# A change to a kernel

A Trainium2 kernel in raw Bass. Each change is traced through the code before it is run; then its result is given, and at the end why.

## The inputs

From the reference program:

~~~python
D_MODEL = 1024
BATCH = 1
SEQ = 512
DEPTH = 1
N_META = 16
SSM_WIDTH = D_MODEL // 2
SSM_GROUP = 16
SSM_GROUPS = SSM_WIDTH // SSM_GROUP
SSM_STATE = 64
MLSTM_WIDTH = D_MODEL // 2
MLSTM_HEADS = 4
MLSTM_HEAD_DIM = MLSTM_WIDTH // MLSTM_HEADS
MLSTM_CHUNK = 64
QK_CONV = 4
FFN_DIM = 2816
FFN_CONV = 3
NORM_EPS = 1e-6
PAD_LOG_INPUT_GATE = -1e4
IN_WIDTHS = (SSM_WIDTH, MLSTM_WIDTH, MLSTM_WIDTH, MLSTM_WIDTH, MLSTM_WIDTH, MLSTM_HEADS, MLSTM_HEADS, D_MODEL, D_MODEL)
IN_SPLITS = tuple(int(s) for s in np.cumsum(IN_WIDTHS)[:-1])
N_IN = int(sum(IN_WIDTHS))
HEAD_DIM = 64
N_HEADS = D_MODEL // HEAD_DIM
N_MOBA = N_HEADS // 4
N_FOX = (N_HEADS - N_MOBA) // 2
N_DIL = N_HEADS - N_MOBA - N_FOX
N_ALIBI = N_MOBA + N_DIL
MOBA_BLOCK = 256
MOBA_TOPK = 3
MOBA_QCHUNK = 32
FOX_QBLOCK = 128
DIL_PAIRS = ((128, 1), (512, 4), (2048, 16))
DIL_BLOCK = 128
D_FF = 4 * D_MODEL
QKV_COLS = 3 * D_MODEL
FOX_GATE_COLS = N_FOX * HEAD_DIM
W_MOBA = N_MOBA * HEAD_DIM
EPS = 1e-6
def setup_inputs(seed=0):
    out = dict(first_inputs(seed))
    for name, value in second_inputs(seed + 1).items():
        if name != "x":
            out[name + "_2"] = value
    return out
def setup_inputs(seed=0):
    import zlib
    import numpy as np
    out = dict(_drawn_inputs(seed))
    spreads = {}
    factors = {'g_mix_post': 3.292,
     'ssm_lambda_re': 8.0,
     'b_qk_conv': 4.444,
     'g_head_norm': 3.896,
     'g_ffn_pre': 3.214,
     'g_ffn_post': 4.757,
     'b_ffn_conv': 4.746,
     'attn_norm_2': 5.109,
     'b_forget_2': 3.489,
     'q_gain_2': 8.0,
     'k_gain_2': 8.0,
     'out_gain_2': 6.346,
     'mlp_norm_2': 4.356}
    for name, (base, spread) in spreads.items():
        noise = np.random.default_rng([zlib.crc32(name.encode()), seed]).standard_normal(out[name].shape)
        drawn = base * np.exp(spread * noise) if base else spread * noise
        out[name] = __import__('jax').numpy.asarray(drawn.astype(out[name].dtype))
    for name, factor in factors.items():
        out[name] = (out[name] * factor).astype(out[name].dtype)
    return out
~~~

## The kernel

This version passes the check below. Parts that the changes do not touch are left out, as marked.

~~~python
import math
from contextlib import contextmanager
import concourse.bass as bass
import numpy as np
from concourse import mybir
P = 128
D_MODEL = 1024
KT = D_MODEL // P
SEQ, META = 512, 16
T1 = SEQ + META
HALF = T1 // 2
SSM_W, SSM_GROUP, SSM_STATE = 512, 16, 64
PAIRS = SSM_W // SSM_GROUP // 2
CT = SSM_W // P
STEP = 4
CHUNKS = T1 // STEP
SEG = CHUNKS // 2
HEADS1 = 4
FFN_TILES = 2816 // P
HEADS2, HD = 16, 64
N_MOBA, N_FOX = 4, 6
EPS = 1e-6
NEG = -1e30
LOOK = 2
RING = 4
PRE, POST = (0, 2, 4, 5), (1, 3)
# ... lines 27 to 32 stand in the diff
VT_AFTER, VT_BANK = 15, (6, 6, 4, 6)
CONV_LAG = 5
U_U, U_GATES, U_Q, U_K, U_V, U_O, U_GA = 0, 4, 5, 9, 13, 17, 21
U_GLU = U_GA + 16
U_MERGE = U_GLU + 2
U_OUT = U_MERGE + KT
U_FFN = U_OUT + KT
FFN_CHUNKS = (8, 8, 6)
U_V2 = U_FFN + 2 * FFN_TILES + 3 * KT
# ... lines 42 to 48 left out
_COLS = [("g_mix_pre", 8), ("g_mix_post", 8), ("g_ffn_pre", 8), ("g_ffn_post", 8), ("b_qk", 8), ("w_qk", 32),
         ("g_head", 4), ("ssm_d", 4), ("attn_norm", 8), ("mlp_norm", 8), ("out_gain", 8), ("q_gain", 8),
         ("k_gain", 8), ("ffn_conv", 4 * FFN_TILES), ("lam_re", PAIRS), ("lam_im", PAIRS), ("log_dt", PAIRS),
# ... lines 52 to 65 left out
    def do(self, ins, sem=None):
        sem = sem or self.steps
        ins.then_inc(sem, 1)
        self.n[sem.name] = self.n.get(sem.name, 0) + 1
        self.last = (sem, self.value(sem))
    def fence(self):
        if self.last is not None:
            self.eng.wait_ge(*self.last)
    @contextmanager
    def loop(self, trips, per_trip):
        before = dict(self.n)
# ... lines 77 to 81 left out
        for sem, k in per_trip.items():
# ... lines 83 to 90 left out
def build(nc, w_units, x_t, cols_in, consts_in, sel_in, ssm_b_in, ssm_c_in, alibi_in, dil_in, out):
# ... lines 92 to 94 left out
    def fixed(name, shape, dt=fp32):
        t = nc.alloc_sbuf_tensor_at(name, [P] + shape, dt, offset=place[0])
        place[0] += (4 * math.prod(shape) + 31) // 32 * 32
        return t
    def region(size):
        at = place[0]
        place[0] += size
        return at
    def at(name, shape, where, dt=fp32):
        return nc.alloc_sbuf_tensor_at(name, [P] + shape, dt, offset=where)
# ... lines 105 to 115 left out
    consts = fixed("consts", [5, P])
    ident, ones, blk64, mask_st, mask_qk = (consts[:, j, :] for j in range(5))
    sel = fixed("sel", [4, P])
    cols = fixed("cols", [N_COLS])
    small = fixed("small", [500])
# ... lines 121 to 123 left out
    R = region(16 * T1 * 4 + 3 * 4 * T1 * 4)
# ... lines 125 to 130 left out
    b_t = [at(f"b_tmp{j}", [PAIRS * 32], Z2 + 2048 * j) for j in range(4)]
    b_raw = at("b_raw", [2, PAIRS * 32], Z2 + 8512)
# ... lines 133 to 135 left out
    ysum = at("y_sum", [KT, T1], Z2)
    u = at("u", [CT, 4, CHUNKS], Zu)
    ya = at("y_a", [CT, T1], Zu)
    Wm = at("w_mlstm", [1360], Zu)
    num = at("num", [T1], Zu + 5440)
    b_pow = [at("b_pow0", [2, PAIRS * 32], Zv), at("b_pow1", [2, PAIRS * 32], Zv + 4096),
             at("b_pow2", [2, PAIRS * 32], Z2 + 12608), at("b_pow3", [2, PAIRS * 32], Z2 + 8512)]
    vs = at("v_tok", [5, 512], Zv)
    eye32 = at("eye32", [32], Zv + 8192)
# ... lines 145 to 150 stand in the diff
    c_t = [at(f"c_tmp{j}", [PAIRS * 32], R + 49536 + 2048 * j) for j in range(4)]
    G = at("gates", [2 * KT, T1], R)
    og = at("o_gate", [HEADS1, T1], R + 16 * T1 * 4)
    yahi = at("ya_hi", [CT, T1], R + 20 * T1 * 4, f32r)
    yalo = at("ya_lo", [CT, T1], R + 24 * T1 * 4, f32r)
    fahi = at("ffn_hi", [KT, SEQ], R, f32r)
    falo = at("ffn_lo", [KT, SEQ], R + 16384, f32r)
    gp = [at(f"gate_pad{j}", [T1 + 2], R + 32768 + 2144 * j) for j in range(2)]
    cg = [at(f"gate_conv{j}", [SEQ], R + 37056 + 2048 * j) for j in range(2)]
    tup = [at(f"up{j}", [SEQ], R + 41152 + 2048 * j) for j in range(2)]
    ctmp = at("conv_tmp", [SEQ], R + 45312)
    V = at("v2_tok", [4, D_MODEL], R)
    sgf = at("fox_gate", [3, SEQ], R + 16384)
    qa = [at(f"q_aug{j}", [2, SEQ], R + 22528 + 8192 * j) for j in range(2)]
    ka = [at(f"k_aug{j}", [2, SEQ], R + 22528 + 4096 + 8192 * j) for j in range(2)]
    qr = [at(f"qk_raw{j}", [SEQ], R + 38912 + 2048 * j) for j in range(2)]
    Pb = [at(f"probs{j}", [3, SEQ], R + 43008 + 6144 * j) for j in range(2)]
    vT2 = [at(f"v2T{j}", [SEQ], R + 43008 + 2048 * j) for j in range(2)]
    qtmp = at("qk_tmp", [SEQ], R + 55296)
# ... lines 170 to 175 left out
    mahi = at("mlp_hi", [KT, SEQ], R, f32r)
    malo = at("mlp_lo", [KT, SEQ], R + 16384, f32r)
    rl = [at(f"relu{j}", [SEQ], R + 32768 + 2048 * j) for j in range(2)]
    r2 = [at(f"relu_sq{j}", [SEQ], R + 36864 + 2048 * j) for j in range(2)]
    ot = [at(f"out_tile{j}", [SEQ], R + 40960 + 2048 * j) for j in range(2)]
    PS = nc.alloc_psum_tensor("ps", [P, 8, 512], fp32)
    sems = {}
    def sem(name):
        if name not in sems:
            sems[name] = nc.alloc_semaphore(name)
        return sems[name]
# ... lines 187 to 189 left out
    act_steps, dve_steps, pool_steps = sem("act_steps"), sem("dve_steps"), sem("pool_steps")
    SLOTS = ("t", "f", "s", "c", "e1", "e2", "th", "k", "ca", "rho", "dt", "phi", "cm1", "sphi", "den", "em1", "cphi",
             "r", "nr", "ni", "r2", "p2r", "p2i", "ar", "r4", "zr", "zi", "p4r", "p4i")
    def sm(name):
        j = PAIRS * SLOTS.index("ni" if name == "ai" else name)
        return small[:, j:j + PAIRS]
    r2c = small[:, 0:20]
    nm, rsum, rinv = (small[:, 32 + 8 * j:40 + 8 * j] for j in range(3))
    gms, gy, gtmp = (small[:, 64 + 16 * j:76 + 16 * j] for j in range(3))
    def col(name, j=0, n=1, p0=0, p1=P):
        return cols[p0:p1, COL[name] + j:COL[name] + j + n]
    def pair(slot):
        return PS[:, 2 * slot:2 * slot + 2, 0:HALF]
    def two(t):
        return t.rearrange("p (a b) -> p a b", a=2)
    def f32(t):
        return t.bitcast(fp32)
    S_OFF = [0, 528, 928, 1200, 1344]
    S_LEN = [T1 - P * j for j in range(5)]
    QB = [(0, 0), (2, 0), (0, 128), (1, 0)]
    block = nc.Block()
    with block as block:
# ... lines 212 to 220 stand in the diff
                             if not isinstance(r, int) else w_units[r + s]).then_inc(raw_in[j], 16)
            trips = (UNITS - RING) // RING
            with sp.Fori(0, trips) as i:
                for j in range(RING):
                    load(RING + j, i * RING, j)
            for n in range(RING + trips * RING, UNITS):
                load(n, 0, n % RING)
            for m in range(KT):
                sp.wait_ge(sem("out_ready"), m + 1)
                sp.dma_start(out[:, m * SEQ:(m + 1) * SEQ], ot[m % 2][:, :]).then_inc(sem(f"out_done{m % 2}"), 16)
            for j in range(2):
                sp.wait_ge(sem(f"out_done{j}"), 16 * KT // 2)
        @block.scalar
        def _(act):
# ... lines 235 to 243 left out
            def squares(norm, src, first_wait):
                for m in range(KT):
# ... lines 246 to 249 left out
                    else:
                        if m >= 3:
                            act.wait_ge(sem("sq_added"), 6 * POST.index(norm) + m - 2)
                        A.do(dn.activation(sq[m % 2][:, 0:src(m).shape[-1]], src(m), ACT.Square), sem("sq_ready"))
            def tile_square(norm, m, src):
                if m == 0 and norm:
                    act.wait_ge(sem("rs_ready"), norm)
                if m >= 2:
                    act.wait_ge(sem("tile_summed"), (KT - 1) * PRE.index(norm) + m - 1)
                A.do(dn.activation(sq[m % 2][:, 0:src.shape[-1]], src, ACT.Square), sem("tile_sq"))
# ... lines 260 to 289 stand in the diff
                A.do(dn.activation(acc[0:4, :], acc[0:4, :], ACT.Identity, bias=col("b_f", 0, 1, 0, 4)), sem("gate_z"))
                act.wait_ge(sem("gate_abs"), 1)
                A.do(dn.activation(sq[1][0:4, :], sq[1][0:4, :], ACT.Exp))
                A.fence()
                A.do(dn.activation(sq[1][0:4, :], sq[1][0:4, :], ACT.Ln, bias=1.0), sem("gate_ln"))
            def chunk_tokens(t):
                act.wait_ge(evacuated, t + 1)
                for g in range(4):
                    for s in range(STEP):
                        A.do(dn.activation(u[32 * s:32 * s + 32, t, g, :], sq[t % 2][32 * g:32 * g + 32, s:T1:STEP], ACT.Copy),
                             sem("u_ready") if g == 3 and s == STEP - 1 else None)
            def conv_taps(m):
# ... lines 302 to 308 left out
                A.do(dn.activation(cv[m % 2][:, :], src, ACT.Identity, bias=col("b_qk", m), scale=col("w_qk", 24 + m)))
                for k in range(1, 4):
                    if k == 3:
                        act.wait_ge(sem("tap_added"), 3 * m + 1)
                    A.do(dn.activation(sq[k % 2][:, 0:T1 - k], src[:, 0:T1 - k], ACT.Identity,
                                       scale=col("w_qk", 8 * (3 - k) + m)), sem("tap_ready"))
            def mlstm_weights(h):
# ... lines 316 to 320 left out
                A.do(dn.activation(two(sq[1][:, :]), PS[:, 6:8, 0:HALF], ACT.Exp, scale=-2.0), sem("bc_done"))
# ... lines 322 to 340 left out
                A.do(dn.activation(two(acc[:, :]), PS[:, 6:8, 0:HALF], ACT.Square), sem("densq_ready"))
                A.do(dn.activation(two(num[:, :]), PS[:, 4:6, 0:HALF], ACT.Copy))
                A.do(dn.activation(two(sq[0][:, :]), PS[:, 4:6, 0:HALF], ACT.Square), sem("numsq_ready"))
            def mlstm_out(h):
                act.wait_ge(sem("z_ready"), h + 1)
                A.do(dn.activation(sq[1][:, :], acc[:, :], ACT.Abs_reciprocal_sqrt), sem("sd_ready"))
                act.wait_ge(sem("yb_pre"), h + 1)
                A.do(dn.activation(ybhi[:, h, :], num[:, :], ACT.Copy), sem("yb_hi"))
            for n in range(U_GLU):
# ... lines 350 to 355 stand in the diff
                    gate_rows()
                if n in B_AFTER:
                    ri = B_AFTER.index(n)
                    for s in range(STEP):
# ... lines 360 to 365 stand in the diff
                                               PS[32 * g:32 * g + 32, 4 + s, :].rearrange("p (a b) -> p a b", a=CT),
                                               ACT.Copy), sem("bt_copied") if g == 3 else None)
                if 0 <= n - U_Q - CONV_LAG <= 2 * HEADS1:
                    m = n - U_Q - CONV_LAG
                    if m < 2 * HEADS1:
                        conv_taps(m)
                    if m:
                        act.wait_ge(sem("tap_added"), 3 * m)
                        A.do(dn.activation(qk[:, m - 1, :], cv[(m - 1) % 2][:, :], ACT.Silu), sem("qk_ready"))
# ... lines 375 to 378 left out
                if n == K_AFTER:
                    act.wait_ge(sem("kz"), 1)
                    act.wait_ge(sem("k_mm"), 1)
                    for s in range(STEP):
                        for g in range(4):
                            k = 32 * (STEP - s)
# ... lines 385 to 387 left out
                if n in Y_AFTER:
                    t = Y_AFTER.index(n)
                    act.wait_ge(sem("y_mm"), t + 1)
                    for g in range(4):
                        for s in range(STEP):
                            c0 = CHUNKS * (g % 2)
                            A.do(dn.activation(ya[32 * g:32 * g + 32, t, s:T1:STEP],
                                               PS[32 * s:32 * s + 32, 4 + g // 2, c0:c0 + CHUNKS], ACT.Gelu_apprx_tanh),
                                 sem("ya_ready") if g == 3 and s == STEP - 1 else None)
# ... lines 397 to 430 left out
            act.dma_start(x[:, :, :], x_t.rearrange("p (a b) -> p a b", a=KT)).then_inc(sem("x_again"), 16)
# ... lines 432 to 437 left out
            A.do(dn.activation(small[:, 481:482], small[:, 490:491], ACT.Abs_reciprocal_sqrt))
# ... lines 439 to 443 left out
            for m in range(KT):
                act.wait_ge(sem("x1_ready"), m + 1)
                A.do(dn.activation(hhi[:, m, :], x[:, m, :], ACT.Identity, scale=col("g_ffn_pre", m)), sem("h2_hi"))
                tile_square(2, m, x[:, m, :])
# ... lines 448 to 461 left out
            for tiles in FFN_CHUNKS:
# ... lines 463 to 470 left out
                if f0 == FFN_TILES:
                    A.fence()
                    A.do(dn.activation(small[:, 481:482], small[:, 490:491], ACT.Abs_reciprocal_sqrt))
# ... lines 474 to 480 left out
            for m in range(KT):
                act.wait_ge(sem("x2_ready"), m + 1)
                A.do(dn.activation(hhi[:, m, 0:SEQ], x[:, m, META:T1], ACT.Identity, scale=col("attn_norm", m)), sem("h3_hi"))
                tile_square(4, m, x[:, m, META:T1])
# ... lines 485 to 500 left out
            A.do(dn.activation(fox[0][0:N_FOX, :], fox[0][0:N_FOX, :], ACT.Identity,
                               bias=col("b_forget", 0, 1, 0, N_FOX)), sem("fox_z"))
# ... lines 503 to 511 left out
            def qk_rsqrt(i, w):
                act.wait_ge(sem("qms_ready"), 2 * i + w + 1)
                A.do(dn.activation((acc, rows)[w][:, 0:SEQ], sq[w][:, 0:SEQ], ACT.Abs_reciprocal_sqrt), sem("qrs_ready"))
# ... lines 515 to 538 left out
            def group_rsqrt(n, g0, g1):
                act.wait_ge(sem("gms_ready"), n)
                A.do(dn.activation(gy[:, 4 * g0:4 * g1], gms[:, 4 * g0:4 * g1], ACT.Abs_reciprocal_sqrt), sem("grs_ready"))
# ... lines 542 to 570 left out
            for m in range(KT):
# ... lines 572 to 575 left out
                else:
                    A.do(dn.activation(hhi[:, m, 0:SEQ], PS[:, 2 + m % 6, :], ACT.Identity, scale=col("out_gain", m)),
# ... lines 578 to 580 left out
            for m in range(KT):
# ... lines 582 to 584 left out
                A.do(dn.activation(hhi[:, m, 0:SEQ], x[:, m, META:T1], ACT.Identity, scale=col("mlp_norm", m)), sem("h4_hi"))
                tile_square(5, m, x[:, m, META:T1])
# ... lines 587 to 613 left out
        def _(dve):
            Dv = Order(dve, dve_steps)
            v = nc.vector
            M, A_, S_ = ALU.mult, ALU.add, ALU.subtract
# ... lines 618 to 622 left out
            def tt(o, a, b, op, s=None):
                Dv.do(v.tensor_tensor(o, a, b, op), s)
            def ts(o, a, s1, s2, op0, op1=None, s=None):
                if op1 is None:
                    Dv.do(v.tensor_scalar(o, a, s1, None, op0), s)
                else:
                    Dv.do(v.tensor_scalar(o, a, s1, s2, op0, op1), s)
            def stt(o, a, sc, b, op0, op1, s=None):
                Dv.do(v.scalar_tensor_tensor(out=o, in0=a, scalar=sc, in1=b, op0=op0, op1=op1), s)
            def rstd(norm, n):
# ... lines 633 to 636 left out
                ts(shape(rs), sums, 1.0 / D_MODEL, EPS, M, A_, sem("ms_ready"))
# ... lines 638 to 640 left out
            def newton(ms, y, tmp, dst, s=None):
                stt(tmp, y, -0.5, y, M, M)
                Dv.fence()
                tt(tmp, tmp, ms, M)
                Dv.fence()
                stt(dst, tmp, 1.5, y, A_, M, s)
            def seq(*ops):
                for op in ops:
                    Dv.fence()
# ... lines 650 to 678 stand in the diff
                tt(sm("cm1"), sm("s"), sm("s"), M)
                stt(sm("sphi"), sm("s"), 2.0, sm("c"), M, M)
                tt(sm("den"), lr, lr, M)
                tt(sm("e1"), li, li, M)
                seq(lambda: Dv.do(v.reciprocal(sm("e2"), sm("e2"))))
                ts(sm("cm1"), sm("cm1"), -2.0, None, M)
                tt(sm("den"), sm("den"), sm("e1"), A_)
            def discretise_2():
                seq(lambda: stt(sm("em1"), sm("th"), 2.0, sm("e2"), M, M))
                ts(sm("cphi"), sm("cm1"), 1.0, None, A_)
                Dv.do(v.reciprocal(sm("den"), sm("den")))
                seq(lambda: ts(sm("r"), sm("em1"), 1.0, None, A_))
                tt(sm("nr"), sm("em1"), sm("cphi"), M)
                seq(lambda: tt(sm("nr"), sm("nr"), sm("cm1"), A_))
                tt(sm("ni"), sm("r"), sm("sphi"), M)
                tt(sm("r2"), sm("r"), sm("r"), M)
                tt(sm("p2r"), sm("sphi"), sm("sphi"), M)
                tt(sm("e1"), sm("cphi"), sm("cphi"), M)
                stt(sm("p2i"), sm("sphi"), 2.0, sm("cphi"), M, M)
            def discretise_3():
                seq(lambda: ts(sm("ar"), sm("nr"), 1.0, None, A_))
                tt(sm("p2r"), sm("e1"), sm("p2r"), S_)
                tt(sm("r4"), sm("r2"), sm("r2"), M)
                tt(sm("e2"), sm("nr"), lr, M)
                tt(sm("th"), sm("ni"), li, M)
                tt(sm("s"), sm("ni"), lr, M)
                tt(sm("c"), sm("nr"), li, M)
                seq(lambda: tt(sm("zr"), sm("e2"), sm("th"), A_))
                tt(sm("zi"), sm("s"), sm("c"), S_)
                Dv.fence()
                tt(sm("e1"), sm("p2r"), sm("p2r"), M)
                tt(sm("e2"), sm("p2i"), sm("p2i"), M)
                stt(sm("p4i"), sm("p2r"), 2.0, sm("p2i"), M, M)
                seq(lambda: tt(sm("zr"), sm("zr"), sm("den"), M))
                tt(sm("zi"), sm("zi"), sm("den"), M)
                tt(sm("p4r"), sm("e1"), sm("e2"), S_, sem("lam_dve"))
            for m in range(KT):
                dve.wait_ge(sem("h1_hi"), m + 1)
# ... lines 717 to 730 stand in the diff
            for t in range(CT):
                ts(dmat[:, t, :], eye32[:, :], col("ssm_d", t), 0.0, M, A_, sem("d_ready"))
            def wide(name):
                return sm(name).unsqueeze(2).to_broadcast([P, PAIRS, 32])
            def b_step(j):
                if j == 0:
                    dve.wait_ge(sem("ssm_b_in"), 16)
                src = b_raw if j == 0 else b_pow[j - 1]
                cr, ci = (wide("zr"), wide("zi")) if j == 0 else (wide("ar"), wide("ai"))
                sr, si = (src[:, k, :].rearrange("p (a b) -> p a b", b=32) for k in range(2))
                t3 = [t[:, :].rearrange("p (a b) -> p a b", b=32) for t in b_t]
                Dv.fence()
                tt(t3[0], sr, cr, M)
                tt(t3[1], si, ci, M)
                tt(t3[2], sr, ci, M)
                tt(t3[3], si, cr, M)
                Dv.fence()
                tt(b_pow[j][:, 0, :], b_t[0][:, :], b_t[1][:, :], S_)
                tt(b_pow[j][:, 1, :], b_t[2][:, :], b_t[3][:, :], A_, sem("b_ready"))
            def gate_rows():
                lf, ii = sq[1][0:4, :], sq[0][0:4, :]
                dve.wait_ge(sem("gate_z"), 1)
                stt(sq[1][0:4, :], acc[0:4, :], -1.0, acc[0:4, :], M, ALU.min, sem("gate_abs"))
                ts(ii, ii, col("b_i", 0, 1, 0, 4), None, A_)
                dve.wait_ge(sem("gate_ln"), 1)
                Dv.fence()
                stt(lf, acc[0:4, :], 0.0, lf, ALU.min, S_)
# ... lines 758 to 760 left out
                tt(ii, ii, acc[0:4, :], S_)
# ... lines 762 to 766 left out
                ts(lf, lf, 0.0, None, ALU.max)
                Dv.fence()
                tt(rows[0:4, :], acc[0:4, :], lf, S_)
# ... lines 770 to 772 left out
            def rotate(t, sg):
                m0, m1, m2, m3 = (t_[:, :, :] for t_ in rot)
                pr, pi = (ph[:, k, 4 * t:4 * t + 4, :] for k in range(2))
# ... lines 776 to 778 left out
                if sg == 0:
                    dve.wait_ge(sem("e_mm"), t + 1)
                    if t == 0:
                        dve.wait_ge(sem("ssm_tables"), 2)
# ... lines 783 to 787 left out
                tt(m0, er, pr, M)
                tt(m1, ei, pi, M)
                tt(m2, ei, pr, M)
                tt(m3, er, pi, M, sem("e_used") if sg else None)
                Dv.fence()
                tt(m0, m0, m1, A_)
                tt(m2, m2, m3, S_)
# ... lines 795 to 801 left out
                tt(m1, m0, pr, M)
                tt(m3, m2, pi, M)
                Dv.fence()
                tt(X[:, 0, :, 1 + c0:1 + c0 + SEG], m1, m3, S_)
                Dv.fence()
                tt(m1, m0, pi, M)
                tt(m3, m2, pr, M)
                Dv.fence()
                tt(X[:, 1, :, 1 + c0:1 + c0 + SEG], m1, m3, A_, sem("x_ready") if sg else None)
            def mlstm_probs(h):
# ... lines 812 to 814 left out
                stt(two(Wm[:, 0:T1]), PS[:, 6:8, 0:HALF], sc, two(Wm[:, 0:T1]), M, M)
                for j, (bank, c) in {1: (5, 0), 2: (4, 0), 3: (4, 272), 4: (4, 416)}.items():
                    k = min(P, S_LEN[j])
                    w = Wm[0:k, S_OFF[j]:S_OFF[j] + S_LEN[j]]
                    stt(w, PS[0:k, bank, c:c + S_LEN[j]], sc, w, M, M, sem("p_ready") if j == 4 else None)
            def mlstm_den(h):
# ... lines 821 to 824 left out
                ts(acc[:, :], acc[:, :], EPS, 1e-36, M, A_)
            def mlstm_out(h):
                dve.wait_ge(sem("ss_mm"), h + 1)
                Dv.fence()
                stt(two(acc[:, :]), PS[:, 4:6, 0:HALF], 1.0 / P, two(acc[:, :]), M, A_, sem("z_ready"))
# ... lines 830 to 836 left out
                stt(num[:, :], num[:, :], col("g_head", h), og[:, h, :], M, M, sem("yb_pre"))
                dve.wait_ge(sem("yb_hi"), h + 1)
                tt(yblo[:, h, :], num[:, :], f32(ybhi[:, h, :]), S_, sem("yb_lo"))
            for n in range(U_GLU):
                if n - 1 in E_AFTER:
                    rotate(E_AFTER.index(n - 1), 1)
# ... lines 843 to 856 left out
                    tt(two(qk[:, n - U_Q, :]), pair(s), two(rs[:, :]), M, evacuated)
                elif n < U_O:
                    j = n - U_V
                    if j == 2:
                        Dv.fence()
                    if j == 3:
                        dve.wait_ge(sem("vt_mm"), 1)
                    tt(two(vT[j][:, :]), pair(s), two(rs[:, :]), M, evacuated)
                elif n < U_GA:
# ... lines 866 to 873 stand in the diff
                    rotate(E_AFTER.index(n), 0)
                if U_O <= n < U_GA:
                    j = n - U_O
                    dve.wait_ge(sem("ya_hi"), j + 1)
                    tt(yalo[:, j, :], ya[:, j, :], f32(yahi[:, j, :]), S_, sem("ya_lo"))
                if n >= U_GA - 1:
                    h, k = divmod(n - (U_GA - 1), 4)
                    if h < HEADS1:
                        (lambda h: None, mlstm_probs, mlstm_den, mlstm_out)[k](h)
# ... lines 883 to 892 left out
            for m in range(CT):
                dve.wait_ge(sem("ya2_hi"), m + 1)
                tt(yalo[:, m, :], ya[:, m, :], f32(yahi[:, m, :]), S_, sem("ya2_lo"))
# ... lines 896 to 899 left out
            with Dv.loop(2, {lo_ready: 4, evacuated: 4, sem("mg_pre"): 4, sem("mg_lo"): 4, dve_steps: 4}) as i:
                for j in range(4):
# ... lines 902 to 911 left out
                    tt(hlo[one].rearrange("p a b -> p (a b)"), sq[j % 2][:, :],
                       f32(hhi[one].rearrange("p a b -> p (a b)")), S_, sem("mg_lo"))
# ... lines 914 to 919 left out
            def residual(norm, gain, n, c0, ready, hi, lo, pre):
                rstd(norm, n)
                for m in range(KT + 1):
                    if m < KT:
# ... lines 924 to 926 left out
                        else:
                            dve.wait_ge(sem("y_scaled"), (KT - OWN_SCALED) * POST.index(norm) + m - OWN_SCALED + 1)
                        stt(x[:, m, c0:T1], ysum[:, m, 0:n], col(gain, m), x[:, m, c0:T1], M, A_, sem(ready))
                    if m:
                        dve.wait_ge(sem(hi), m)
                        stt(hlo[:, m - 1, 0:n], x[:, m - 1, c0:T1], col(pre, m - 1), f32(hhi[:, m - 1, 0:n]), M, S_, sem(lo))
# ... lines 933 to 940 left out
            def ffn_lo(f, rf, fl, rfl):
                dve.wait_ge(sem("fa_hi"), rf + (f + 1))
                pick = (slice(None), slice(fl, fl + 1) if isinstance(rfl, int) else bass.ds(rfl + fl, 1), slice(None))
                tt(falo[pick].rearrange("p a b -> p (a b)"), tup[f % 2][:, :],
                   f32(fahi[pick].rearrange("p a b -> p (a b)")), S_, sem("fa_lo"))
# ... lines 946 to 964 left out
            for c, tiles in enumerate(FFN_CHUNKS):
# ... lines 966 to 999 left out
            stt(fl_, fz, -1.0, fz, M, ALU.min, sem("fox_abs"))
            dve.wait_ge(sem("fox_ln"), 1)
            stt(fl_, fz, 0.0, fl_, ALU.min, S_)
# ... lines 1003 to 1005 left out
            ts(fz, fz, -1.0, None, M, None, sem("fox_ready"))
# ... lines 1007 to 1017 left out
            def qk_ms(i, w):
                n = U_QK2 + 2 * i + w
                dve.wait_ge(sem("qstat_mm"), 2 * i + w + 1)
                ts(sq[w][:, 0:SEQ], PS[:, n % 2, :], (1.0, 1.0 / HD)[w], (HD * EPS, EPS)[w], M, A_, sem("qms_ready"))
            def qk_norm(i, w):
# ... lines 1023 to 1029 left out
                for hh in range(2):
                    a = slice(64 * hh, 64 * hh + 64)
                    g = cols[a, COL[("q_gain", "k_gain")[w]] + i:COL[("q_gain", "k_gain")[w]] + i + 1]
                    stt(dst[0:64, hh, :], qr[w][a, :], g, sq[w][a, 0:SEQ], M, M, sem("aug_ready"))
# ... lines 1034 to 1043 left out
            def weigh(i, hh):
# ... lines 1045 to 1047 left out
                for t in range(4):
# ... lines 1049 to 1051 left out
                    Dv.do(v.tensor_tensor_reduce(out=Pb[hh][:, bank, c:c + w], in0=Pb[hh][:, bank, c:c + w],
                                                 in1=dil[:, 1, P * (3 - t):SEQ], scale=1.0, scalar=0.0, op0=M, op1=A_,
# ... lines 1054 to 1058 left out
            def attn_out(i, hh):
# ... lines 1060 to 1062 left out
                Dv.do(v.reciprocal(rinv[:, 4 * hh:4 * hh + 4], rsum[:, 4 * hh:4 * hh + 4]))
# ... lines 1064 to 1067 left out
            def group_ms(g0, g1):
                dve.wait_ge(sem("group_sq"), 4 * g1)
                for g in range(g0, g1):
                    a, b = GROUPS[g]
                    c = gms[:, 4 * g:4 * g + 4]
                    ts(c, c, 1.0 / (b - a), EPS, M, A_, sem("gms_ready"))
# ... lines 1074 to 1119 left out
            for t in range(4):
                ts(yq[:, t, a:b], yq[:, t, a:b], gms[:, 8 + t:9 + t], 0.0, M, A_, sem("dil_scaled"))
            for m in range(KT):
                dve.wait_ge(sem("yt_mm"), m + 1)
                src = PS[:, 2 + m % 6, :]
                if m in FOX_TILES:
                    dve.wait_ge(sem("sgf_ready"), 3)
                    stt(qr[m % 2][:, :], src, col("out_gain", m), sgf[:, m - FOX_TILES[0], :], M, M, sem("yfox_pre"))
                    dve.wait_ge(sem("y2_hi"), m + 1)
                    tt(hlo[:, m, 0:SEQ], qr[m % 2][:, :], f32(hhi[:, m, 0:SEQ]), S_, sem("y2_lo"))
                else:
                    dve.wait_ge(sem("y2_hi"), m + 1)
                    stt(hlo[:, m, 0:SEQ], src, col("out_gain", m), f32(hhi[:, m, 0:SEQ]), M, S_, sem("y2_lo"))
# ... lines 1133 to 1137 left out
            for m in range(KT):
                dve.wait_ge(sem("h4_hi"), m + 1)
                stt(hlo[:, m, 0:SEQ], x[:, m, META:T1], col("mlp_norm", m), f32(hhi[:, m, 0:SEQ]), M, S_, sem("h4_lo"))
            def mlp_up(s, r, f, rf, fl):
# ... lines 1142 to 1146 left out
                stt(r2[p][:, :], PS[:, s % 2, :], 0.0, rl[p][:, :], ALU.max, M, evacuated)
                dve.wait_ge(sem("ma_hi"), rf + (f + 1))
                tt(malo[:, fl, :], r2[p][:, :], f32(mahi[:, fl, :]), S_, sem("ma_lo"))
# ... lines 1150 to 1182 left out
        def _(pool):
            Po = Order(pool, pool_steps)
            g = nc.gpsimd
            g_ts = g.tensor_scalar
            M, A_, S_ = ALU.mult, ALU.add, ALU.subtract
            def tt(o, a, b, op, s=None):
                Po.do(g.tensor_tensor(o, a, b, op), s)
            def post_norm(norm, n):
                for m in range(1, KT - 1):
                    pool.wait_ge(sem("sq_ready"), KT * POST.index(norm) + m + 1)
                    Po.fence()
                    tt(acc[:, 0:n], acc[:, 0:n], sq[m % 2][:, 0:n], A_, sem("sq_added"))
# ... lines 1195 to 1200 stand in the diff
            Po.do(g.tensor_copy(pi[:, :, 0:1], sm("p4i").unsqueeze(2)))
            m = 1
            while m < SEG:
                k = min(m, SEG - m)
                br, bi = (q[:, :, m - 1:m].to_broadcast([P, PAIRS, k]) for q in (pr, pi))
                t4 = [t[:, 0:PAIRS * k].rearrange("p (a b) -> p a b", a=PAIRS) for t in c_t]
                Po.fence()
                tt(t4[0], pr[:, :, 0:k], br, M)
                tt(t4[1], pi[:, :, 0:k], bi, M)
                tt(t4[2], pr[:, :, 0:k], bi, M)
                tt(t4[3], pi[:, :, 0:k], br, M)
                Po.fence()
# ... lines 1213 to 1221 stand in the diff
                t3 = [t[:, :].rearrange("p (a b) -> p a b", b=32) for t in c_t]
                Po.fence()
                tt(t3[0], cr, wr, M)
                tt(t3[1], cn, wi, M)
                tt(t3[2], cn, wr, M)
                tt(t3[3], cr, wi, M)
                Po.fence()
                tt(c_pow[:, 0, :, j + 1, :], t3[0], t3[1], A_)
                tt(c_pow[:, 1, :, j + 1, :], t3[2], t3[3], S_, sem("ssm_tables") if j == STEP - 1 else None)
            pool.wait_ge(sem("bt_mm"), 2 * STEP)
            Po.do(g.memset(kblk[:, :, :, :], 0.0), sem("kz"))
            for m in range(2 * HEADS1):
                for k in range(1, 4):
                    pool.wait_ge(sem("tap_ready"), 3 * m + k)
                    Po.fence()
                    tt(cv[m % 2][:, k:T1], cv[m % 2][:, k:T1], sq[k % 2][:, 0:T1 - k], A_, sem("tap_added"))
                if m == 4:
                    pool.wait_ge(sem("k_mm"), 1)
                    Po.do(g.memset(vs[:, 4, :], 0.0), sem("vz"))
            pool.wait_ge(sem("ya_lo"), CT)
            Po.do(g.memset(Wm[:, S_OFF[4]:S_OFF[4] + 16], 0.0))
            for h in range(HEADS1):
# ... lines 1244 to 1246 left out
                Po.fence()
# ... lines 1248 to 1252 left out
            for tiles in FFN_CHUNKS:
                for q in range(tiles):
                    src, dst = gp[f % 2], cg[f % 2]
                    w = [col("ffn_conv", 4 * f + k) for k in range(4)]
# ... lines 1257 to 1259 left out
                    Po.do(g.tensor_scalar(dst[:, :], src[:, META:META + SEQ], w[0], w[3], M, A_))
                    for k in (1, 2):
                        Po.fence()
                        Po.do(g.tensor_scalar(ctmp[:, :], src[:, META + k:META + k + SEQ], w[k], 0.0, M, A_))
                        Po.fence()
# ... lines 1265 to 1282 left out
            for g in range(2):
                a, b = GROUPS[g]
                for t in range(4):
                    Po.do(g_ts(yq[:, t, a:b], yq[:, t, a:b], gms[:, 4 * g + t:4 * g + t + 1], 0.0, M, A_), sem("yn_ready"))
        @block.tensor
        def _(pe):
            mm = nc.tensor.matmul
            def unit(s, r, xhi, xlo, outs, ready=None, base=0, blocks=None, last_of_unit=True, after=None):
                blocks = blocks or [(k, k) for k in range(KT)]
                for b, (kw, kx) in enumerate(blocks):
# ... lines 1293 to 1295 left out
                    for a, (wt, xt) in enumerate(((whi, xhi), (whi, xlo), (wlo, xhi))):
# ... lines 1297 to 1315 left out
            def post_stat(norm, n):
                pe.wait_ge(sem("sq_added"), 6 * (POST.index(norm) + 1))
                column_sums(n, acc, True, False)
                pe.wait_ge(sem("sq_ready"), KT * (POST.index(norm) + 1))
                column_sums(n, sq[1], False, True).then_inc(sem("stat_mm"), 1)
            def tile_sum(norm, n, m):
                pe.wait_ge(sem("tile_sq"), KT * PRE.index(norm) + m + 1)
                column_sums(n, sq[m % 2], m == 0, m == KT - 1).then_inc(sem("tile_summed" if m < KT - 1 else "stat_mm"), 1)
            def b_transposes(ri):
                pe.wait_ge(sem("b_ready"), STEP)
                if ri == 0:
                    pe.wait_ge(sem("ms_ready"), 1)
                for s in range(STEP):
# ... lines 1329 to 1333 left out
            def gate_transposes():
                pe.wait_ge(sem("bt_copied"), 2 * STEP)
# ... lines 1336 to 1340 left out
            def ssm_in(t):
# ... lines 1342 to 1344 left out
                else:
                    pe.wait_ge(sem("k_ready"), STEP)
# ... lines 1347 to 1354 left out
            def ssm_kernel():
                pe.wait_ge(sem("ssm_tables"), 2)
                pe.wait_ge(sem("d_ready"), CT)
                pe.wait_ge(sem("e_used"), 1)
                for t in range(CT):
                    for g in range(4):
# ... lines 1361 to 1364 left out
                        for ri in range(2):
                            ins = mm(PS[q, 4, P * t:P * t + P], b_pow[0][:, ri, c],
                                     c_pow[:, ri, 4 * t + g, 0:STEP, :].rearrange("p s c -> p (s c)"), start=False,
                                     stop=(ri == 1), skip_group_check=True, tile_position=(0, 32 * g))
                ins.then_inc(sem("k_mm"), 1)
            def ssm_out(t):
# ... lines 1371 to 1375 left out
                for g in range(4):
                    y = PS[:, 4 + g // 2, CHUNKS * (g % 2):CHUNKS * (g % 2) + CHUNKS]
                    mm(y, kblk[:, t, g, :], u[:, t, g, :], start=True, stop=False)
                    for ri in range(2):
                        ins = mm(y, c_pow[:, ri, 4 * t + g, 1:STEP + 1, :].rearrange("p s c -> p (s c)"), X[:, ri, g, 0:CHUNKS], start=False, stop=(ri == 1))
# ... lines 1381 to 1393 left out
            def mlstm_broadcast(h):
                pe.wait_ge(sem("sel_in"), 16)
# ... lines 1396 to 1399 left out
                for p0, b in ((0, 4), (32, 6)):
                    for k in range(2):
                        ins = mm(PS[:, b + k, 0:HALF], sel[p0:p0 + 4, h, :], rows[p0:p0 + 4, HALF * k:HALF * k + HALF],
# ... lines 1403 to 1431 left out
            pe.wait_ge(sem("consts_in"), 16)
            for n in range(U_GLU):
# ... lines 1434 to 1438 left out
                if n in B_AFTER:
                    b_transposes(B_AFTER.index(n))
# ... lines 1441 to 1444 left out
                if n in Y_AFTER:
                    ssm_out(Y_AFTER.index(n))
                if n in E_AFTER:
                    ssm_in(E_AFTER.index(n))
# ... lines 1449 to 1499 left out
            for c, tiles in enumerate(FFN_CHUNKS):
# ... lines 1501 to 1635 left out
def kernel(x, meta_tokens, g_mix_pre, g_mix_post, w_in, b_gates, ssm_lambda_re, ssm_lambda_im, ssm_b_re, ssm_b_im,
# ... lines 1637 to 1678 left out
    x_t = np.ascontiguousarray(tokens.T.reshape(KT, P, T1).transpose(1, 0, 2)).reshape(P, KT * T1)
# ... lines 1680 to 1685 left out
    def pairs(a):
        return np.asarray(a).reshape(PAIRS, P).T
    parts = {
# ... lines 1689 to 1696 left out
        "log_dt": pairs(np.repeat(np.asarray(ssm_log_dt)[0][:, None], SSM_STATE, 1)),
# ... lines 1698 to 1702 left out
    consts = np.concatenate([p == f, np.ones((P, P)), p // HD == f // HD, np.where(p > f, NEG, 0.0),
                             np.where(f > p, NEG, 0.0)], 1).astype(np.float32)
    sel = np.zeros((36, HEADS1, P), np.float32)
    for h in range(HEADS1):
        sel[h, h] = sel[32 + h, h] = 1.0
# ... lines 1708 to 1718 left out
    def diagonal(re, im):
        t = np.zeros((2, SSM_STATE, 2, PAIRS, 2, SSM_GROUP), np.float32)
        for k, a in enumerate((re, im)):
            for g in range(2):
                t[g, :, k, :, g, :] = a.reshape(PAIRS, 2, SSM_STATE, SSM_GROUP)[:, g].transpose(1, 0, 2)
# ... lines 1724 to 1726 left out
    arrays = {"w_units": w_units, "x_t": x_t, "cols": cols, "consts": consts, "sel": sel.reshape(36, -1),
# ... lines 1728 to 1735 left out
~~~

## The check

Each version is built for the chip and then run in the instruction-level simulator with its race detector on. The run must end, and the outputs must be finite and agree with the reference within bounds. A version can fail by a data race, a semaphore race, a deadlock, NaN or inf, wrong values, a read of memory that it has not written, or a refusal by the build. The simulator fills memory that was never written with NaN and refuses most reads of bytes that still belong to an earlier tile.

## Change 1, to the kernel above

~~~diff
--- before.py
+++ after.py
@@ -27,6 +27,7 @@
 OWN_SCALED = 2
 GROUPS = ((0, 256), (256, 640), (640, 1024))
 FOX_TILES = (2, 3, 4)
+X_PARTS = (0, 1, 2, 4, 6, 8)
 B_AFTER, GATE_AFTER, K_AFTER = (5, 6), 7, 9
 E_AFTER, Y_AFTER = (8, 10, 12, 14), (11, 13, 15, 16)
 BANK_DONE = (3, 2, 3, 4)
@@ -145,6 +146,7 @@
     dmat = at("d_diag", [CT, 32], Zv + 8320)
     c_pow = at("c_pow", [2, PAIRS, STEP + 1, 32], R)
     bT = at("b_T", [2, CT, 4, P], R + 20480)
+    c_raw = at("c_raw", [2, PAIRS * 32], R + 20480)
     ph = at("phase", [2, PAIRS, SEG], R + 36864)
     rot = [at(f"rot{j}", [4, SEG], R + 45312 + 1056 * j) for j in range(4)]
     xst = [at(f"x_state{j}", [2, 4, CHUNKS + 1], R + 49536 + 4256 * j) for j in range(2)]
@@ -212,9 +214,15 @@
         @block.sync
         def _(sp):
             sp.dma_start(cols[:, :], cols_in).then_inc(sem("cols_in"), 16)
-            sp.dma_start(consts[:, :, :], consts_in.rearrange("p (a b) -> p a b", a=5)).then_inc(sem("consts_in"), 16)
             for n in range(RING):
                 sp.dma_start(raw[:, n, :], w_units[n]).then_inc(raw_in[n], 16)
+                if n == 0:
+                    sp.dma_start(consts[:, :, :], consts_in.rearrange("p (a b) -> p a b", a=5)).then_inc(sem("consts_in"), 16)
+                if n == 1:
+                    sp.dma_start(b_raw[:, :, :], ssm_b_in.rearrange("p (a b) -> p a b", a=2)).then_inc(sem("ssm_b_in"), 16)
+                if n == 2:
+                    sp.dma_start(c_raw[:, :, :], ssm_c_in.rearrange("p (a b) -> p a b", a=2)).then_inc(sem("ssm_c_in"), 16)
+            sp.dma_start(sel[0:36, :, :], sel_in.rearrange("p (a b) -> p a b", a=4)).then_inc(sem("sel_in"), 16)
             def load(s, r, j):
                 sp.wait_ge(lo_ready, r + (s - RING + 1))
                 sp.dma_start(raw[:, j, :], w_units[bass.ds(r + s, 1), :, :].rearrange("a p c -> p (a c)")
@@ -260,30 +268,28 @@
             def rsqrt(norm, n):
                 act.wait_ge(sem("ms_ready"), norm + 1)
                 A.do(dn.activation(acc[:, 0:n], rs[:, 0:n], ACT.Abs_reciprocal_sqrt), sem("rsqrt_ready"))
-            for j in range(4):
-                act.dma_start(x[:, 2 * j:2 * j + 2, :],
-                              x_t[:, 2 * j * T1:(2 * j + 2) * T1].rearrange("p (a b) -> p a b", a=2)
+            for j, m0 in enumerate(X_PARTS[:-1]):
+                m1 = X_PARTS[j + 1]
+                act.dma_start(x[:, m0:m1, :], x_t[:, m0 * T1:m1 * T1].rearrange("p (a b) -> p a b", a=m1 - m0)
                               ).then_inc(sem(f"x_in{j}"), 16)
-            act.dma_start(b_raw[:, :, :], ssm_b_in.rearrange("p (a b) -> p a b", a=2)).then_inc(sem("ssm_b_in"), 16)
-            act.dma_start(c_pow[:, :, :, 0, :], ssm_c_in.rearrange("p (a b c) -> p a b c", a=2, c=32)).then_inc(sem("ssm_c_in"), 16)
-            act.dma_start(sel[0:36, :, :], sel_in.rearrange("p (a b) -> p a b", a=4)).then_inc(sem("sel_in"), 16)
-            act.wait_ge(sem("cols_in"), 16)
-            A.do(dn.activation(sm("t"), col("log_dt", 0, PAIRS), ACT.Tanh, scale=1.0 / 16), sem("lam_act"))
+            def step_sizes():
+                A.do(dn.activation(sm("t"), col("log_dt", 0, PAIRS), ACT.Tanh, scale=1.0 / 16), sem("lam_act"))
             def phase_functions():
                 act.wait_ge(sem("lam_dve"), 1)
                 A.do(dn.activation(sm("s"), sm("f"), ACT.Sin, scale=0.5))
                 A.do(dn.activation(sm("c"), sm("ca"), ACT.Sin))
                 A.do(dn.activation(sm("th"), sm("rho"), ACT.Tanh, scale=0.5), sem("lam_act"))
             act.wait_ge(sem("eps_set"), 1)
+            A.do(dn.activation(small[:, 481:482], small[:, 490:491], ACT.Abs_reciprocal_sqrt))
+            act.wait_ge(sem("cols_in"), 16)
             for m in range(KT):
-                act.wait_ge(sem(f"x_in{m // 2}"), 16)
+                if m in X_PARTS:
+                    act.wait_ge(sem(f"x_in{X_PARTS.index(m)}"), 16)
                 A.do(dn.activation(hhi[:, m, :], x[:, m, :], ACT.Identity, scale=col("g_mix_pre", m)), sem("h1_hi"))
-                tile_square(0, m, x[:, m, :])
                 if m == 0:
                     split_hi(0)
-                if m == 1:
-                    phase_functions()
-                if m == 3:
+                tile_square(0, m, x[:, m, :])
+                if m == 5:
                     split_hi(1)
             def gate_rows():
                 act.wait_ge(evacuated, U_GATES + 1)
@@ -350,6 +356,9 @@
                 split_hi(n + LOOK)
                 if n == 0:
                     rsqrt(0, T1)
+                    step_sizes()
+                if n == 1:
+                    phase_functions()
                 if n < U_GATES:
                     chunk_tokens(n)
                 if n == U_GATES:
@@ -360,6 +369,7 @@
                         act.wait_ge(sem("bt_mm"), ri * STEP + s + 1)
                         if ri == 0 and s == 0:
                             act.wait_ge(sem("lam_dve"), 2)
+                            act.wait_ge(sem("ssm_tables"), 1)
                         q = slice(32 * (STEP - 1 - s), 32 * (STEP - s))
                         for g in range(4):
                             A.do(dn.activation(bT[q, ri, :, g, :],
@@ -650,29 +660,30 @@
                     op()
             Dv.do(v.memset(small[:, 490:491], EPS), sem("eps_set"))
             lr, li = col("lam_re", 0, PAIRS), col("lam_im", 0, PAIRS)
-            dve.wait_ge(sem("lam_act"), 1)
             MAGIC, C1 = 1.5 * 2.0 ** 23, 6.28125
             C2 = float(np.float32(np.float64(2 * math.pi) - C1))
             C2 = float(np.frombuffer((np.float32(C2).view(np.uint32) & np.uint32(0xFFFFF000)).tobytes(), np.float32)[0])
             C3 = 2 * math.pi - C1 - C2
-            ts(sm("e1"), sm("t"), 1.0, None, A_)
-            ts(sm("e2"), sm("t"), -1.0, 1.0, M, A_)
-            seq(lambda: Dv.do(v.reciprocal(sm("e2"), sm("e2"))),
-                lambda: tt(sm("e1"), sm("e1"), sm("e2"), M),
-                lambda: tt(sm("e1"), sm("e1"), sm("e1"), M),
-                lambda: tt(sm("e1"), sm("e1"), sm("e1"), M),
-                lambda: tt(sm("dt"), sm("e1"), sm("e1"), M),
-                lambda: tt(sm("rho"), lr, sm("dt"), M),
-                lambda: tt(sm("phi"), li, sm("dt"), M),
-                lambda: ts(sm("k"), sm("phi"), 1.0 / (2 * math.pi), None, M),
-                lambda: ts(sm("k"), sm("k"), MAGIC, None, A_),
-                lambda: ts(sm("k"), sm("k"), MAGIC, None, S_),
-                lambda: stt(sm("f"), sm("k"), -C1, sm("phi"), M, A_),
-                lambda: stt(sm("f"), sm("k"), -C2, sm("f"), M, A_),
-                lambda: stt(sm("f"), sm("k"), -C3, sm("f"), M, A_),
-                lambda: ts(sm("f"), sm("f"), math.pi, -math.pi, ALU.min, ALU.max),
-                lambda: stt(sm("ca"), sm("f"), -1.0, sm("f"), M, ALU.max),
-                lambda: ts(sm("ca"), sm("ca"), -0.5, math.pi / 2, M, A_, sem("lam_dve")))
+            def step_sizes():
+                dve.wait_ge(sem("lam_act"), 1)
+                ts(sm("e1"), sm("t"), 1.0, None, A_)
+                ts(sm("e2"), sm("t"), -1.0, 1.0, M, A_)
+                seq(lambda: Dv.do(v.reciprocal(sm("e2"), sm("e2"))),
+                    lambda: tt(sm("e1"), sm("e1"), sm("e2"), M),
+                    lambda: tt(sm("e1"), sm("e1"), sm("e1"), M),
+                    lambda: tt(sm("e1"), sm("e1"), sm("e1"), M),
+                    lambda: tt(sm("dt"), sm("e1"), sm("e1"), M),
+                    lambda: tt(sm("rho"), lr, sm("dt"), M),
+                    lambda: tt(sm("phi"), li, sm("dt"), M),
+                    lambda: ts(sm("k"), sm("phi"), 1.0 / (2 * math.pi), None, M),
+                    lambda: ts(sm("k"), sm("k"), MAGIC, None, A_),
+                    lambda: ts(sm("k"), sm("k"), MAGIC, None, S_),
+                    lambda: stt(sm("f"), sm("k"), -C1, sm("phi"), M, A_),
+                    lambda: stt(sm("f"), sm("k"), -C2, sm("f"), M, A_),
+                    lambda: stt(sm("f"), sm("k"), -C3, sm("f"), M, A_),
+                    lambda: ts(sm("f"), sm("f"), math.pi, -math.pi, ALU.min, ALU.max),
+                    lambda: stt(sm("ca"), sm("f"), -1.0, sm("f"), M, ALU.max),
+                    lambda: ts(sm("ca"), sm("ca"), -0.5, math.pi / 2, M, A_, sem("lam_dve")))
             def discretise_1():
                 dve.wait_ge(sem("lam_act"), 2)
                 ts(sm("e2"), sm("th"), -1.0, 1.0, M, A_)
@@ -717,14 +728,8 @@
                 stt(hlo[:, m, :], x[:, m, :], col("g_mix_pre", m), f32(hhi[:, m, :]), M, S_, sem("h1_lo"))
                 if m == 0:
                     split_lo(0)
-                if m == 2:
-                    discretise_1()
-                if m == 4:
-                    discretise_2()
                 if m == 5:
                     split_lo(1)
-                if m == 6:
-                    discretise_3()
             dve.wait_ge(sem("consts_in"), 16)
             Dv.do(v.tensor_reduce(eye32[:, :], ident.rearrange("p (g c) -> p c g", g=4), AX.X, A_))
             Dv.fence()
@@ -866,8 +871,15 @@
                     tt(two(og[:, n - U_O, :]), pair(s), two(rs[:, :]), M, evacuated)
                 else:
                     tt(two(G[:, n - U_GA, :]), pair(s), two(rs[:, :]), M, evacuated)
-                if n < 4:
-                    b_step(n)
+                if n == 0:
+                    step_sizes()
+                if n == 1:
+                    discretise_1()
+                    discretise_2()
+                    discretise_3()
+                    b_step(0)
+                if 2 <= n <= STEP:
+                    b_step(n - 1)
                 if n == U_GATES:
                     gate_rows()
                 if n in E_AFTER:
@@ -1195,6 +1207,10 @@
                 pool.wait_ge(sem("rs_ready"), norm + 1)
                 for m in range(OWN_SCALED, KT):
                     tt(ysum[:, m, 0:n], ysum[:, m, 0:n], rs[:, 0:n], M, sem("y_scaled"))
+            pool.wait_ge(sem("ssm_c_in"), 16)
+            cre, cim = (c_raw[:, k, :].rearrange("p (a b) -> p a b", b=32) for k in range(2))
+            Po.do(g.tensor_scalar(c_pow[:, 0, :, 0, :], cre, 1.0, None, M))
+            Po.do(g.tensor_scalar(c_pow[:, 1, :, 0, :], cim, -1.0, None, M), sem("ssm_tables"))
             pool.wait_ge(sem("lam_dve"), 2)
             pr, pi = ph[:, 0, :, :], ph[:, 1, :, :]
             Po.do(g.tensor_copy(pr[:, :, 0:1], sm("p4r").unsqueeze(2)))
@@ -1213,9 +1229,6 @@
                 tt(pr[:, :, m:m + k], t4[0], t4[1], S_)
                 tt(pi[:, :, m:m + k], t4[2], t4[3], A_)
                 m += k
-            pool.wait_ge(sem("ssm_c_in"), 16)
-            Po.fence()
-            Po.do(g.tensor_scalar(c_pow[:, 1, :, 0, :], c_pow[:, 1, :, 0, :], -1.0, None, M), sem("ssm_tables"))
             wr, wi = (sm(k).unsqueeze(2).to_broadcast([P, PAIRS, 32]) for k in ("ar", "ai"))
             for j in range(STEP):
                 cr, cn = (c_pow[:, k, :, j, :] for k in range(2))
~~~

### Trace

1. Hunks in the diff's order.
 - `X_PARTS` gives five x loads in place of four and adds semaphore `x_in4`.
 - `c_raw` is [2, 512] fp32, 4096 bytes at R + 20480, sharing bytes with `bT`.
 - The sync queue interleaves consts, b_raw, c_raw and sel with the raw loads.
 - The scalar queue loses its `b_raw`, `ssm_c_in` and `sel` loads. Its Tanh moves into `step_sizes`, the `cols_in` wait moves, a dummy rsqrt into small[481] is added, and `tile_square` and `split_hi` change places.
 - Scalar unit loop: `step_sizes` at n == 0, `phase_functions` at n == 1.
 - Scalar `bT` copies gain `wait_ge(sem("ssm_tables"), 1)`.
 - Vector: `step_sizes` at n == 0, the three discretise parts and `b_step(0)` at n == 1, `b_step(1..3)` at n = 2..4.
 - Pool: two early `tensor_scalar` from `c_raw` into `c_pow` row 0; the in-place negation goes.

2. x loads. `zip` of parts: j = 0 covers 0:1, j = 1 covers 1:2, j = 2 covers 2:4, j = 3 covers 4:6, j = 4 covers 6:8. Does each m wait on its own load? m = 0, 1, 2, 4, 6 are in `X_PARTS` and give indices 0 to 4; m = 3 rides on 2:4, m = 5 on 4:6, m = 7 on 6:8. Each semaphore has one DMA adding 16, and the wait is for the full 16, which the Trainium skill's DMA page requires. The vector engine reads x only after `h1_hi`.

3. `cols`. `act.wait_ge(sem("cols_in"), 16)` now stands before the first `col("g_mix_pre", m)` and before the Tanh. The vector engine's first read of `cols` follows `h1_hi`, and lr and li are read after `lam_act` 1. The dummy rsqrt needs only `eps_set`, which it follows; column 481 is above the 29·16 = 464 columns of slots, and 490 holds EPS.

4. Do the bytes of `c_raw` belong to something live at the start? `c_pow` is 2·16·5·32·4 = 20480 bytes, so it ends at R + 20480, where `c_raw` begins and runs to R + 24576. `ph` starts at R + 36864 and `c_t` at R + 49536. Only `bT` (16384 bytes from R + 20480) shares bytes among the printed early buffers. Its ri = 0 half is 8192 bytes, so the ri = 0 copies overwrite `c_raw`.

5. Could a `bT` copy land before pool has read `c_raw`? The first copy is ri = 0, s = 0, and it is preceded by `act.wait_ge(sem("ssm_tables"), 1)`. The increment sits on the second pool instruction, which reads k = 1. The first, which reads k = 0, increments only `pool_steps`. The GPSIMD page says cores are not held together between instructions, but each core serves its own partitions in order, and an instruction completes only when all eight cores are done. So completion of the second implies that each core has finished its share of the first. The wait covers both reads.

6. Does the DMA precede the pool reads? `pool.wait_ge(sem("ssm_c_in"), 16)` stands directly before them. The operands are SBUF, [P, 16, 32] on both sides; the source is dense and the destination row step is 160 elements. The DRAM view `(a b)` with a = 2 holds the same order as the old `(a b c)` with c = 32. The factors 1.0 and -1.0 give the old row 0 contents.

7. `ssm_tables` counts: 1 after the imaginary row, 2 at j == 3, with only pool adding. Waits for 2 elsewhere therefore still mean the complete table. Is row 0 visible to the power loop? The loop starts with `Po.fence()` on the last pool step, later in the same queue than both row writes, and partitions stay on the same core. That closes.

8. Scalar and vector handshake. Scalar n = 0: `split_hi(2)`, rsqrt, Tanh raises `lam_act` to 1, then `chunk_tokens(0)` waits evacuated 1. Vector n = 0: unit 0 is evacuated, then `step_sizes` waits `lam_act` 1 and ends with `lam_dve` 1. Scalar n = 1: `phase_functions` waits `lam_dve` 1 and raises `lam_act` to 2. Vector n = 1: evacuation, then `discretise_1` waits `lam_act` 2. Is there a cycle? Scalar needs evacuated 1 to get there, and that was given before the vector engine's first new wait. No cycle is visible. The body of `split_hi` is left out; a wait of `split_hi(3)` for an earlier unit's matmuls would need nothing beyond vector n = 1's evacuation.

9. Does running the discretise parts back to back expose a read after write? `discretise_1` ends with cm1 and den; `discretise_2` opens with `seq`, whose fence covers both. r is written after the next fence, and the nr `seq` fences again before `ni = r*sphi`. `discretise_3` fences before ar, and p2r and e1 were written before that fence. zr and zi are fenced before their multiplication by den; e1 and e2 are fenced before p4r. `b_step(0)` has `Dv.fence()` on `lam_dve` 2 before zr and zi are read. The added adjacency is covered throughout.

10. `b_step` timing. At n = 2, 3, 4 the calls are b_step(1), (2), (3), so `b_ready` reaches 4 after unit 4. Tensor's `b_transposes` at n = 5 waits for 4, and the vector engine reaches that without anything of unit 5. `b_pow[3]` shares Z2 + 8512 with `b_raw`, read only in step 0 and separated by fences. If qk lies at Z2 (its placement is left out), its first tile is written at n = 5, still after the last `b_t` reads and after the fences of `gate_rows`. `b_raw` has its wait for 16 in step 0.

11. `small` columns 0:20 are `r2c` as well as slots t and f. t and f are last read in `step_sizes` at n = 0, ahead of the gate transposes at n = 7 as far as printed.

12. Order in the opening loop. `split_hi(1)` moves from m = 3 to m = 5, behind `tile_square(0, 5)`, which waits `tile_summed` 4. Those sums need tiles 0 to 3 squared, consts, and perhaps unit 0 blocks. Vector's `split_lo(1)` comes at m = 5 after `h1_lo` 6, so nothing for tiles 0 to 3 depends on unit 1 as printed. The tensor lines that interleave sums are left out. `consts_in` on the sync queue waits for nothing, and tensor waits for it.

13. `sel_in`, `consts_in` and `ssm_b_in` keep one DMA of 16 each, with waits by their readers. Sync issues all of them before the first `lo_ready` wait, so the moved loads cannot be stuck behind it.

14. Weighing. No certain fault is found. The riskiest new access is the overwrite of `c_raw` by `bT`, closed by `act.wait_ge(sem("ssm_tables"), 1)`. Residual risk lies in left-out lines: the tensor interleave and any early use of R + 20480. The forecast is a pass.

Verdict before the run: it passes the check (chance of passing: 88 in 100).

### Result

The version passed the check. It also gave the right result on a Trainium2 chip.

## Why change 1 passed

A near version failed with a data race:

~~~text
RaceCondition: Single-core race (core 0)
WRITE(b_T_90) without proper synchronization with prior op READ(c_raw_91) which is Pool instruction #50, but this WRITE is only synchronized with Pool instructions through #4.
Prior Instruction I-4926 :  PL TensorScalarPtr wait:S[pool_steps]>=44 out=[dt.float32@c_pow_89_set:[[5120, 128], [160, 16], [1, 32]]] in=[dt.float32@c_raw_91_set:[[1024, 128], [1, 512]], 1] op0=AluOpType.mult reverse0=False op1=AluOpType.bypass reverse1=False apply_transpose=False is_tensor_scalar_addr=False is_scalar_tensor_tensor=False is_tensor_tensor_scan=False negate_second_output=False  update:S[pool_steps]++1
[cut]
~~~

From that version to this one:

~~~diff
--- before.py
+++ after.py
@@ -370,4 +370,5 @@
                         if ri == 0 and s == 0:
                             act.wait_ge(sem("lam_dve"), 2)
+                            act.wait_ge(sem("ssm_tables"), 1)
                         q = slice(32 * (STEP - 1 - s), 32 * (STEP - s))
                         for g in range(4):
@@ -1207,4 +1208,8 @@
                 for m in range(OWN_SCALED, KT):
                     tt(ysum[:, m, 0:n], ysum[:, m, 0:n], rs[:, 0:n], M, sem("y_scaled"))
+            pool.wait_ge(sem("ssm_c_in"), 16)
+            cre, cim = (c_raw[:, k, :].rearrange("p (a b) -> p a b", b=32) for k in range(2))
+            Po.do(g.tensor_scalar(c_pow[:, 0, :, 0, :], cre, 1.0, None, M))
+            Po.do(g.tensor_scalar(c_pow[:, 1, :, 0, :], cim, -1.0, None, M), sem("ssm_tables"))
             pool.wait_ge(sem("lam_dve"), 2)
             pr, pi = ph[:, 0, :, :], ph[:, 1, :, :]
@@ -1225,9 +1230,4 @@
                 tt(pi[:, :, m:m + k], t4[2], t4[3], A_)
                 m += k
-            pool.wait_ge(sem("ssm_c_in"), 16)
-            Po.fence()
-            cre, cim = (c_raw[:, k, :].rearrange("p (a b) -> p a b", b=32) for k in range(2))
-            Po.do(g.tensor_scalar(c_pow[:, 0, :, 0, :], cre, 1.0, None, M))
-            Po.do(g.tensor_scalar(c_pow[:, 1, :, 0, :], cim, -1.0, None, M), sem("ssm_tables"))
             wr, wi = (sm(k).unsqueeze(2).to_broadcast([P, PAIRS, 32]) for k in ("ar", "ai"))
             for j in range(STEP):
~~~

The change puts `c_raw` at R + 20480, on the first 4096 bytes of `bT`. Pool reads it into row 0 of `c_pow`, and scalar later overwrites it with the `bT` copies. Two edits separate this version from the near one. The scalar queue has `act.wait_ge(sem("ssm_tables"), 1)` before the ri = 0, s = 0 copy. Pool makes both `c_raw` reads before `pool.wait_ge(sem("lam_dve"), 2)`, and the second read carries that increment. Pool's own queue order brings the first read along.

The near version read `c_raw` after the `while m < SEG` loop, just before the power loop, and had no such wait. Its message names that pair: WRITE(b_T_90) against READ(c_raw_91), Pool instruction #50, while the write was synchronized only through #4. The printed instruction multiplies `c_raw` into the `c_pow` output and updates `pool_steps`, so it is likely the k = 0 read. Scalar's `lam_dve` 2 and `bt_mm` waits say nothing about those reads. Moving them earlier shortens the wait; the new wait supplies the order. Whether either edit alone passes is not run.

The rule comes from the message and the code: a write over shared bytes that another engine's instruction reads needs a wait reached from the read's completion. The old kernel had no `c_raw`; the DMA wrote `c_pow` directly.

The trace in hindsight. The forecast was right. Step 5 decided it: it asked whether a `bT` copy could land before pool read `c_raw` and closed it with the `ssm_tables` wait, covering both reads. Step 4 supplied the overlap, 4096 bytes inside the 8192-byte ri = 0 half.

Step 11 is false: "t and f are last read in `step_sizes` at n == 0". `phase_functions` reads `sm("f")` with `ACT.Sin` at scalar n == 1. The gate transposes come after n == 1, so the conclusion stands as far as printed. Step 2 speaks of a `zip` of parts, but the code uses `enumerate(X_PARTS[:-1])`; the ranges it lists are right.

Steps 8, 10, 11 and 12 rested partly on left-out lines: `split_hi`, the place of `qk`, the writer of `r2c`, and tensor's interleaving. The pass settles those doubts for the check, and the chip run gave the right result.

To carry over. When a change stages an input in bytes that a later tile overwrites, find the last reader on the other engine and check that the first overwrite waits on a semaphore which that reader, or a later instruction ordered behind it, increments.
